# A change to a kernel

A Trainium2 kernel in Tile. Each change is traced through the code before it is run; then its result is given, and at the end why.

## The inputs

From the reference program:

~~~python
D_MODEL = 1024
BATCH = 1
SEQ = 128
DEPTH = 2
DEC_BATCH = 1
DEC_SEQ = 256
PAST_LEN = 128
GRID_W = 64
H_A = 8
KV_A = 2
HD_A = 64
H_B = 8
NOPE_B = 64
ROPE_B = 32
VD_B = 64
KV_RANK = 256
D_RNN = 1024
RNN_BLOCKS = 8
RNN_BS = D_RNN // RNN_BLOCKS
RNN_CONV = 4
RNN_PAD = (2, 1)
RG_C = 8.0
D_FF = 2816
FFN_CONV = 3
FFN_PAD = (1, 1)
N_BRANCH = 3
Q_BLOCK = 128
ROPE_THETA = 10000.0
EPS = 1e-6
QA_W = H_A * HD_A
KA_W = KV_A * HD_A
QB_W = H_B * (NOPE_B + ROPE_B)
IN_SECTIONS = (QA_W, KA_W, KA_W, QB_W, KV_RANK, ROPE_B, D_RNN, D_RNN, N_BRANCH * D_MODEL)
IN_SPLITS = tuple(sum(IN_SECTIONS[:i + 1]) for i in range(len(IN_SECTIONS) - 1))
IN_WIDTH = sum(IN_SECTIONS)
kernel_name = 'hybrid_flow_gqa_mla_rglru_convffn_step'
~~~

The reference program's inputs, by name, type and shape:

~~~text
x_prompt: float32 [1, 128, 1024]
x_sample: float32 [1, 256, 1024]
c: float32 [1, 1024]
cache_gqa_k: float32 [1, 2, 128, 2, 64]
cache_gqa_v: float32 [1, 2, 128, 2, 64]
cache_mla_ckv: float32 [1, 2, 128, 256]
cache_mla_krope: float32 [1, 2, 128, 32]
state_rglru_fwd: float32 [1, 2, 1024]
state_rglru_bwd: float32 [1, 2, 1024]
c_ctx: float32 [1024]
w_ada: float32 [2, 1024, 6144]
b_ada: float32 [2, 6144]
g_pre_mix: float32 [2, 1024]
g_post_mix: float32 [2, 1024]
g_pre_ffn: float32 [2, 1024]
g_post_ffn: float32 [2, 1024]
w_in: float32 [2, 1024, 6944]
g_qa: float32 [2, 64]
g_ka: float32 [2, 64]
g_ckv: float32 [2, 256]
w_uk: float32 [2, 256, 512]
w_uv: float32 [2, 256, 512]
conv_rnn_w: float32 [2, 4, 1024]
conv_rnn_b: float32 [2, 1024]
w_rg: float32 [2, 2, 8, 128, 128]
b_rg: float32 [2, 2, 1024]
w_ig: float32 [2, 2, 8, 128, 128]
b_ig: float32 [2, 2, 1024]
lam: float32 [2, 2, 1024]
w_oa: float32 [2, 512, 1024]
w_ob: float32 [2, 512, 1024]
w_oc: float32 [2, 1024, 1024]
w_out: float32 [2, 1024, 1024]
w_up: float32 [2, 1024, 5632]
conv_ffn_w: float32 [2, 3, 5632]
conv_ffn_b: float32 [2, 5632]
w_down: float32 [2, 2816, 1024]
~~~

## The kernel

This version passes the check below. Parts that the changes do not touch are left out, as marked.

~~~python
import contextlib
import heapq
import concourse.bass as bass
import concourse.tile as tile
from concourse import mybir
F32 = mybir.dt.float32
F32R = mybir.dt.float32r
I32 = mybir.dt.int32
AF = mybir.ActivationFunctionType
ALU = mybir.AluOpType
AX = mybir.AxisListType
D = 1024
KD = D // 128
DEPTH = 2
# ... lines 15 to 17 left out
TOK = (0, 130, 258)
# ... lines 19 to 23 left out
NRAW, NW = 4, 4
NPEND = {"out": 8, "dn": 4}
BUDGET = {"kva": 2.5, "qa": 2.5, "xr": 2.0, "yr": 2.4, "wg": 1.2, "glw": 2.4, "ckr": 3.0, "qb": 3.0}
EVENTS = {"oc": 2, "qb": 1, "gl": 1, "oa": 1, "uk": 1}
C_QA, C_KA, C_VA, C_QB, C_CKV, C_KR, C_XR, C_YR, C_GL = 0, 512, 640, 768, 1536, 1792, 1824, 2848, 3872
MCOLS = (("gpm", 8), ("gpf", 8), ("bsh1", 8), ("bsc1", 8), ("bsh2", 8), ("bsc2", 8))
PCOLS = (("crw", 32), ("crb", 8), ("brg", 16), ("big", 16), ("st", 16), ("cfw", 132), ("cfb", 44))
def _offsets(cols):
    off, o = {}, 0
    for n, w in cols:
        off[n] = o
        o += w
# ... lines 36 to 48 stand in the diff
    for i, it in enumerate(items):
        out.append(it)
        while k < len(extra) and (k + 1) * n <= (i + 1) * len(extra):
            out.append(extra[k])
# ... lines 53 to 66 stand in the diff
        w1 += [("xr", l, a), ("xr", l, b), ("yr", l, a), ("yr", l, b),
               ("gl", l, 2, a), ("wg", l, a), ("gl", l, 2, b), ("wg", l, b)]
    s += fill(w1, ada(l, "gt1", "m2a") if l == 0 else [])
    s += [("ckr", l, k) for k in range(4)]
    s += [("qb", l, 0, k) for k in range(4)]
    s += [("oc", l, m) for m in range(KD)]
    s += [("uv", l), ("uk", l, 0)]
    am = []
    for m in range(KD):
        am += [("gl", l, 0, m), ("oa", l, m)]
    for i, it in enumerate(am):
# ... lines 78 to 83 left out
    for m in range(KD):
        bm += [("gl", l, 1, m), ("ob", l, m)]
    s += fill(bm, ada(l, "m2b"))
    s += [("out", l, k) for k in range(KD)]
    s += ada(l, "gt2") + [("norm2", l)]
# ... lines 89 to 91 left out
    s += fill(up, ada(l + 1, "m1a", "m1b", "gt1") if more else [])
    s += [("dn", l, k) for k in range(KF)]
    s += (ada(l + 1, "m2a") if more else []) + [("norm1", l + 1)]
# ... lines 95 to 99 left out
    return s
NO_UNIT = ("norm1", "norm2")
def units_of(items):
    offs, o = [], 0
    for it in items:
        if it[0] in NO_UNIT:
            continue
        offs.append((it, o))
# ... lines 108 to 114 stand in the diff
    TABLES = {AF.Exp: "e", AF.Tanh: "t", AF.Sigmoid: "s", AF.Sqrt: "q", AF.Gelu_apprx_tanh: "g"}
    TABLE, SWEEPS = 1283, 12
    def __init__(self):
        self.ops, self.mem, self.turns, self.bank, self.main, self.joined = [], {}, {}, {}, False, None
        self.table = self.last = None
    def engine(self, name, e):
        plan = self
        class Proxy:
            def __getattr__(self, method):
                f = getattr(e, method)
                return lambda *args, **kw: plan.add(name, method, f, args, kw)
# ... lines 126 to 148 left out
    def cost(self, eng, method, kw, outs, ins):
        n = self.size(outs[0])
        aps = sum(isinstance(kw.get(k), bass.AP) for k in ("scale", "bias", "scalar", "scalar1", "scalar2", "initial"))
        psum = any(a.space == bass.MemoryType.PSUM for a in outs + ins)
        if eng == "PE":
# ... lines 154 to 158 left out
        if eng == "ACT":
            return 0.833 * n + (50 if psum else 94) + 94 * aps + (95 if "accum_out" in kw else 0)
        if eng == "POOL":
# ... lines 162 to 166 left out
    def add(self, eng, method, f, args, kw):
        outs = [kw[k] for k in ("out", "accum_out") if kw.get(k) is not None]
# ... lines 169 to 173 left out
        if op is not None and op.calls:
            assert op.eng == eng
            op.calls.append((f, args, kw))
            op.dur += self.cost(eng, method, kw, outs, ins)
            self.depend(op, outs, ins)
            return
        if op is None:
            op = Op()
        op.i, op.eng, op.calls, op.after, op.before = len(self.ops), eng, [(f, args, kw)], [], {}
        op.dma, op.main = method == "dma_start", self.main
        op.dur = 4.0 * self.size(outs[0]) * 128 / self.DMA_RATE if op.dma else self.cost(eng, method, kw, outs, ins)
        op.slow = eng == "ACT" and any(isinstance(kw.get(k), bass.AP) for k in ("scale", "bias"))
        self.ops.append(op)
# ... lines 187 to 195 left out
    def behind(self, op, i, wait):
        if i != op.i:
            if i not in op.before:
                self.ops[i].after.append(op.i)
            op.before[i] = wait or op.before.get(i, False)
    def depend(self, op, outs, ins):
        before = {}
        for write, aps in ((False, ins), (True, outs)):
            for ap in aps:
                self.touch(op.i, ap, write, before)
                if ap.space == bass.MemoryType.PSUM:
                    for b in {g // 512 for r in self.spans(ap)[0] for g in r}:
                        turns = self.turns.get(b, [])
                        before.update({i: True for i, e in turns if e != op.eng})
                        self.turns[b] = [t for t in turns if t[1] == op.eng] + [(op.i, op.eng)]
        for i in before:
            self.behind(op, i, True)
        if op.eng == "PE":
# ... lines 214 to 218 left out
    def join(self):
        self.joined = Op()
        self.joined.calls = None
        yield
        self.joined = None
    def touch(self, me, ap, write, before):
        runs, p0, p1 = self.spans(ap)
        mem = self.mem.setdefault(ap.tensor.name, {})
        for a, b in runs:
            for g in range(a // self.GRAIN, b // self.GRAIN + 1):
                ga, gb = max(a, g * self.GRAIN), min(b, g * self.GRAIN + self.GRAIN - 1)
                keep = []
                for e in mem.get(g, ()):
                    o, w, x, y, q0, q1 = e
                    if (write or w) and x <= gb and ga <= y and q0 < p1 and p0 < q1:
                        before[o] = True
                        if write and ga <= x and y <= gb and p0 <= q0 and q1 <= p1:
# ... lines 236 to 239 left out
    def lag(self, p, s):
        if p.dma:
            return self.DMA_LAT
        if not s.before[p.i] or p.eng == s.eng == "PE":
            return 0
        return 275 if s.eng == "PE" else 200 if p.eng == "PE" else 200 if s.slow else 135
    def sweep(self, rank, back):
        ops = self.ops
        free, future, ready = {}, {}, {}
        for op in ops:
            op.left, op.at = len(op.after if back else op.before), 0.0
            if op.eng not in free:
                free[op.eng], future[op.eng], ready[op.eng] = 0.0, [], []
            if not op.left:
                heapq.heappush(future[op.eng], (0.0, op.i))
        start, todo = [0.0] * len(ops), len(ops)
        while todo:
# ... lines 257 to 260 left out
            op = ops[heapq.heappop(ready[e])[1]]
            start[op.i] = t
            free[e] = t + op.dur
            for i in (op.before if back else op.after):
                s = ops[i]
                s.at = max(s.at, free[e] + (self.lag(s, op) if back else self.lag(op, s)))
                s.left -= 1
                if not s.left:
                    heapq.heappush(future[s.eng], (s.at, i))
            todo -= 1
        end = max(free.values())
        return [end - start[op.i] - op.dur for op in ops] if back else start, end
    def order(self):
        ops = self.ops
        now, rank = 0.0, [None] * len(ops)
        for op in ops:
            if op.eng == "PE":
                if True:
                    rank[op.i] = now
                now += op.dur
        for op in reversed(ops):
            late = now if rank[op.i] is None else rank[op.i]
            for i in op.after:
                late = min(late, rank[i] - op.dur - self.lag(op, ops[i]))
            rank[op.i] = late
# ... lines 286 to 295 stand in the diff
            f(*args, **kw)
    def emit(self):
        for op in self.order():
            self.issue(op)
def trunk(tc, I, O, depth=DEPTH):
    nc = tc.nc
    with tc.tile_pool(name="sb", bufs=1) as sb, tc.tile_pool(name="ps", bufs=1, space=bass.MemoryType.PSUM) as pp:
        def t(name, shape, dtype=F32):
            return sb.tile([128] + shape, dtype, name=name)
        B = dict(
            PS=pp.tile([128, 8, 512], F32, name="PS"),
            FA=t("FA", [13344]), RA=t("RA", [19040], F32R), HH=t("HH", [KD, NT], F32R), HL=t("HL", [KD, NT], F32R),
            RAW=t("RAW", [NRAW, WIDTH]), WH=t("WH", [NW, WIDTH], F32R), WL=t("WL", [NW, WIDTH], F32R),
            PARM=t("PARM", [DEPTH, NMOD]), PAR=t("PAR", [NPAR]), GV=t("GV", [384]), CST=t("CST", [512]),
            CS=t("CS", [KD, 32]), MOD=t("MOD", [DEPTH, 4, 2, KD]), GEV=t("GEV", [256]), RG=t("RG", [2, DEPTH * 16]),
            NST=t("NST", [16]), SM=t("SM", [256]), XS=tc.dram_tile([3, 128, D], F32, name="x_spill"),
            AS=tc.dram_tile([2 * DEPTH, 128, 256], F32, name="a_spill"))
        plan = Plan()
        _emit(plan, plan.engine("POOL", nc.gpsimd), plan.engine("DVE", nc.vector), plan.engine("ACT", nc.scalar),
              plan.engine("PE", nc.tensor), plan.engine("SP", nc.sync), I, O, depth, B)
        with tc.manual_schedule():
            plan.emit()
def _emit(plan, G, V, A, PE, SP, I, O, depth, B):
    PS, FA, RA, HH, HL, RAW, WH, WL = (B[k] for k in ("PS", "FA", "RA", "HH", "HL", "RAW", "WH", "WL"))
    PARM, PAR, GV, CST, CS, MOD, GEV, RG, NST, SM, XS, AS = (
        B[k] for k in ("PARM", "PAR", "GV", "CST", "CS", "MOD", "GEV", "RG", "NST", "SM", "XS", "AS"))
# ... lines 322 to 332 left out
    def fa(o, *shape):
        return view(FA, o, shape)
# ... lines 335 to 338 left out
    OCH, OCL = ra(0, KD, NT), ra(3088, KD, NT)
    OAH, OAL = ra(6176, 4, NT), ra(7720, 4, NT)
    OBH, OBL = ra(9264, 4, NT), ra(10808, 4, NT)
# ... lines 342 to 351 left out
    P = fa(0, 896)
    PT = [fa(896 + 896 * i, 896) for i in range(3)]
    TG = [fa(3584, NT), fa(3970, NT)]
    TMP = fa(4356, NT)
    T3 = [[[fa(386 * (6 * i + 3 * d + q), NT) for q in range(3)] for d in range(2)] for i in range(2)]
    ACC = fa(4742, KD, NT)
    SCR = [fa(7830, 512), fa(8342, 512)]
    QA = fa(8854, 3, 512)
    VA = fa(10390, 4, 128)
    VB = fa(8854, 4, 512)
    KA = fa(10902, 3, 128)
    CKC = fa(11286, 128)
    U = [fa(11414, NT), fa(11800, NT)]
    YG = [fa(o, NT) for o in (12186, 12572, 7830, 8216)]
    KRT = fa(7830, 512)
    CKS = fa(8342, 2, 128)
    RT = fa(8598, 128)
    CKV = fa(10902, 3, 256)
    KR = fa(11670, 3, 32)
    QB = fa(11766, 3, 384)
    EV = fa(12958, 256)
    X = fa(0, 3, D)
    JUNK = fa(3072, 512)
# ... lines 375 to 383 stand in the diff
    PR = fa(7058, NT)
    LAM = fa(11414, DEPTH * 16)
    IDN = CST[:, 0:128]
    TAB_A = CST[:, 128:384].rearrange("p (t s d) -> p t s d", t=2, s=2)
    TAB_B = CST[:, 384:512].rearrange("p (t s d) -> p t s d", t=2, s=2)
    def par(name, i):
        o = POFF[name] + i
        return PAR[:, o:o + 1]
    SMN = 248
    HALF = SM[:, SMN:SMN + 8]
    smo = [0]
    def small(n):
        if smo[0] + n > SMN:
# ... lines 397 to 400 left out
    def split(hi, lo, src):
        A.activation(out=hi, in_=src, func=AF.Copy)
        V.tensor_tensor(out=lo, in0=src, in1=f(hi), op=ALU.subtract)
# ... lines 404 to 407 left out
    def rsq_many(v, n):
        y, xh, t = small(n), small(n), small(n)
        V.tensor_scalar(out=y.bitcast(I32), in0=v.bitcast(I32), scalar1=-0.5, scalar2=float(0x5F3759DF),
                        op0=ALU.mult, op1=ALU.add)
        V.tensor_scalar(out=xh, in0=v, scalar1=-0.5, scalar2=None, op0=ALU.mult)
        for _ in range(3):
            V.tensor_tensor(out=t, in0=y, in1=y, op=ALU.mult)
            V.tensor_tensor(out=t, in0=t, in1=xh, op=ALU.mult)
            V.scalar_tensor_tensor(out=y, in0=t, scalar=1.5, in1=y, op0=ALU.add, op1=ALU.mult)
        return y
    items = all_items(depth)
    units, _ = units_of(items)
    nu = len(units)
    where = {}
    for n, it in enumerate(items):
        where[it] = n
    uidx = {u: i for i, (u, _) in enumerate(units)}
    spare = {}
    for l in range(depth):
        for k, o in enumerate((6176, 12352, 14400, 8224, 10272)):
            spare[uidx["out", l, k]] = (o, where["ob", l, 1 + 2 * k if k < 3 else KD - 1])
        spare[uidx["dn", l, KF - 4]] = (16984, where["dn", l, KF - 8])
    order = [i for i, (u, _) in enumerate(units) if u[0] != "ada" and i not in spare]
    sidx = {i: j for j, i in enumerate(order)}
    def freed(i):
        u = units[i][0]
        n = {"out": KD, "dn": KF}.get(u[0])
        if n and u[2] >= n - NPEND[u[0]]:
            u = (u[0], u[1], n - 1)
        return where[u]
    need, soon = [], 0
    begin, later = {}, {}
    for i, (u, _) in enumerate(units):
        if u in FIRST:
            begin[i] = fa(FIRST[u], WIDTH)
        elif u[0] == "ada" and u[2:] in LATER and (u[1] or u[2] == "gt2"):
            begin[i] = fa(LATER[u[2:]], WIDTH)
# ... lines 445 to 451 stand in the diff
        else:
            need.append((where[u] - 2, i))
    dorder = [i for _, i in sorted(need)]
    dpos = {i: d for d, i in enumerate(dorder)}
    sorder = [i for i in dorder if i in sidx or i in spare]
    ring = {"dma": 0, "split": 0, "used": 0, "sdone": 0, "item": -1}
    done, ready = [False] * nu, [False] * nu
    def place(i):
# ... lines 460 to 462 left out
        return WH[:, sidx[i] % NW], WL[:, sidx[i] % NW]
    def raw(i):
        return RAW[:, dpos[i] % NRAW]
    def fetch(i, dst):
        u, off = units[i]
        w = unit_width(u)
        SP.dma_start(out=dst[:, 0:w], in_=I["wstream"][off:off + 128 * w].rearrange("(p w) -> p w", p=128))
    def feed():
        moved = True
        while moved:
            moved = False
            d = ring["dma"]
            if d < len(dorder) and (d < NRAW or done[dorder[d - NRAW]]):
                fetch(dorder[d], RAW[:, d % NRAW])
                ring["dma"] += 1
                moved = True
            j = ring["split"]
            if j < len(sorder) and dpos[sorder[j]] < ring["dma"]:
                i = sorder[j]
                if ring["item"] >= spare[i][1] if i in spare else sidx[i] < ring["sdone"] + NW:
                    w = unit_width(units[i][0])
                    wh, wl = place(i)
                    split(wh[:, 0:w], wl[:, 0:w], raw(i)[:, 0:w])
                    done[i] = ready[i] = True
                    ring["split"] += 1
                    moved = True
    def take():
# ... lines 490 to 496 left out
        assert dpos[i] < ring["dma"]
# ... lines 498 to 510 left out
    def mm3(out, lh, ll, rh, rl, start, stop):
        with plan.join():
            PE.matmul(out, lhsT=lh, rhs=rh, start=start, stop=False)
            PE.matmul(out, lhsT=lh, rhs=rl, start=False, stop=False)
            PE.matmul(out, lhsT=ll, rhs=rh, start=False, stop=stop)
    def fm(out, wh, wl, xh, xl, nk):
        wh = wh[:, 0:nk * 128].rearrange("p (k m) -> p k m", k=nk)
        wl = wl[:, 0:nk * 128].rearrange("p (k m) -> p k m", k=nk)
        plan.main = True
        for k in range(nk):
            mm3(out, wh[:, k], wl[:, k], xh[:, k], xl[:, k], k == 0, k == nk - 1)
        plan.main = False
    def tm(outs, wh, wl, k, w0, n, xh, xl, start, stop, tiles=(0, 1, 2)):
        plan.main = True
        for t in tiles:
            c0 = TOK[t]
            mm3(outs[t], xh[:, k, c0:c0 + 128], xl[:, k, c0:c0 + 128], wh[:, w0:w0 + n], wl[:, w0:w0 + n], start, stop)
        plan.main = False
    def start_constants():
        SP.dma_start(out=X[:, 0], in_=I["x0"][:, 0])
        A.dma_start(out=CS[:, :, 0:2], in_=I["cc"])
        SP.dma_start(out=X[:, 1], in_=I["x0"][:, 1])
        SP.dma_start(out=X[:, 2], in_=I["x0"][:, 2])
        A.dma_start(out=CST, in_=I["cst"])
        A.dma_start(out=PARM, in_=I["parm"])
        SP.dma_start(out=LAM, in_=I["lam"])
        V.memset(CS[:, :, 2:32], 0.0)
        V.memset(HALF, -0.5)
        V.memset(f(HH[:, :, 128:130]), 0.0)
        V.memset(f(HL[:, :, 128:130]), 0.0)
        sg = small(16).rearrange("p (k i) -> p k i", k=KD)
        A.activation(out=sg, in_=CS[:, :, 0:2], func=AF.Tanh, scale=0.5)
        V.scalar_tensor_tensor(out=sg, in0=sg, scalar=1.0, in1=CS[:, :, 0:2], op0=ALU.add, op1=ALU.mult)
        V.tensor_scalar(out=CS[:, :, 0:2], in0=sg, scalar1=0.5, scalar2=None, op0=ALU.mult)
        for n in ("gpm", "gpf"):
            g = PARM[:, :, MOFF[n]:MOFF[n] + 8]
            V.tensor_scalar(out=g, in0=g, scalar1=32.0, scalar2=None, op0=ALU.mult)
    def rnn_constants():
        n = DEPTH * 16
        lam = LAM
        x, k, z, s, s2, q = (fa(11414 + n * (1 + i), n) for i in range(6))
        V.tensor_scalar(out=x, in0=lam, scalar1=-1.0, scalar2=None, op0=ALU.mult)
        V.tensor_tensor(out=x, in0=x, in1=lam, op=ALU.min)
        V.tensor_scalar(out=x, in0=x, scalar1=-87.0, scalar2=None, op0=ALU.max)
        V.tensor_scalar(out=s.bitcast(I32), in0=x, scalar1=-1.4426950408889634, scalar2=None, op0=ALU.mult)
        V.tensor_copy(k, s.bitcast(I32))
        V.scalar_tensor_tensor(out=x, in0=k, scalar=0.693359375, in1=x, op0=ALU.mult, op1=ALU.add)
        V.scalar_tensor_tensor(out=x, in0=k, scalar=-2.12194440e-4, in1=x, op0=ALU.mult, op1=ALU.add)
        fact = [1.0]
        for n in range(1, 11):
            fact.append(fact[-1] * n)
        V.tensor_scalar(out=z, in0=x, scalar1=1.0 / fact[10], scalar2=1.0 / fact[9], op0=ALU.mult, op1=ALU.add)
        for n in range(8, -1, -1):
            V.tensor_tensor(out=z, in0=z, in1=x, op=ALU.mult)
            V.tensor_scalar(out=z, in0=z, scalar1=1.0 / fact[n], scalar2=None, op0=ALU.add)
        V.tensor_scalar(out=s.bitcast(I32), in0=k, scalar1=-8388608.0, scalar2=127.0 * 8388608.0, op0=ALU.mult, op1=ALU.add)
        V.tensor_tensor(out=z, in0=z, in1=s, op=ALU.mult)
        V.tensor_scalar(out=s, in0=z, scalar1=2.0, scalar2=None, op0=ALU.add)
        V.reciprocal(out=s, in_=s)
        V.tensor_tensor(out=s, in0=s, in1=z, op=ALU.mult)
        V.tensor_tensor(out=s2, in0=s, in1=s, op=ALU.mult)
        V.tensor_scalar(out=q, in0=s2, scalar1=1.0 / 17, scalar2=1.0 / 15, op0=ALU.mult, op1=ALU.add)
        for n in (13, 11, 9, 7, 5, 3, 1):
            V.tensor_tensor(out=q, in0=q, in1=s2, op=ALU.mult)
            V.tensor_scalar(out=q, in0=q, scalar1=1.0 / n, scalar2=None, op0=ALU.add)
        V.tensor_tensor(out=q, in0=q, in1=s, op=ALU.mult)
        V.tensor_scalar(out=x, in0=lam, scalar1=0.0, scalar2=None, op0=ALU.min)
        V.scalar_tensor_tensor(out=x, in0=q, scalar=-2.0, in1=x, op0=ALU.mult, op1=ALU.add)
        V.tensor_scalar(out=RG[:, 0], in0=x, scalar1=-4.0, scalar2=None, op0=ALU.mult)
        V.tensor_scalar(out=RG[:, 1], in0=x, scalar1=8.0, scalar2=None, op0=ALU.mult)
    ada_bank = {"b": 7}
# ... lines 582 to 587 stand in the diff
                          start=k == 0, stop=k == KD - 1)
        if k < KD - 1:
            return
        if part in ("gt1", "gt2"):
            V.tensor_copy(GEV, PS[:, b, 0:256])
            return
        sub, g = int(part[1]) - 1, "ab".index(part[2])
        V.tensor_copy(EV, PS[:, b, 0:256])
        pt = PS[:, b, 256:512]
        for h in range(2):
            PE.transpose(pt[:, 128 * h:128 * h + 128], EV[:, 128 * h:128 * h + 128], IDN)
        for i in range(2):
            src = pt.rearrange("p (h j r) -> p r j h", h=2, j=4)[:, i]
            for c, n in ((0, "bsh%d"), (1, "bsc%d")):
                dst = MOD[:, l, 2 * sub + c, i, 4 * g:4 * g + 4]
                o = MOFF[n % (sub + 1)] + 4 * g
                V.tensor_tensor(out=dst.rearrange("p (j h) -> p j h", h=2), in0=src[:, 2 * c:2 * c + 2],
                                in1=PARM[:, l, o:o + 4].rearrange("p (j h) -> p j h", h=2), op=ALU.add)
                if c:
                    o = MOFF["gpm" if sub == 0 else "gpf"] + 4 * g
                    V.scalar_tensor_tensor(out=dst, in0=dst, scalar=1.0, in1=PARM[:, l, o:o + 4], op0=ALU.add, op1=ALU.mult)
    def alpha_build(l, which):
        r = 2 * l + which
        bg, al = ROW[0][:, 0:512], ROW[0][:, 512:768]
        A.dma_start(out=bg, in_=I["rows"][r])
        V.tensor_tensor(out=al, in0=GEV, in1=bg[:, 0:256], op=ALU.add)
        V.scalar_tensor_tensor(out=al, in0=al, scalar=32.0, in1=bg[:, 256:512], op0=ALU.mult, op1=ALU.mult)
        A.dma_start(out=AS[r], in_=al)
        for i in range(2):
            A.dma_start(out=AL[:, i].rearrange("p (j n) -> p j n", j=4),
# ... lines 618 to 620 left out
    def rstd(ss, eps):
        v = small(1)
        V.tensor_scalar(out=v, in0=ss[:, 0:1], scalar1=ss[:, 1:2], scalar2=D * eps, op0=ALU.add, op1=ALU.add)
        return rsq_few(v, 1)
    def prenorm_stat(t, xn=None):
        xn = XN[t % 2] if xn is None else xn
        ss = small(2)
        for h, x in enumerate(halves(X[:, t])):
            A.activation(out=JUNK, in_=x, func=AF.Square, accum_out=ss[:, h:h + 1])
        rs = rstd(ss, EPS)
        (x0, x1), (n0, n1) = halves(X[:, t]), halves(xn)
        V.tensor_scalar(out=n0, in0=x0, scalar1=rs, scalar2=None, op0=ALU.mult)
        A.activation(out=n1, in_=x1, func=AF.Copy, scale=rs)
    def prenorm_T(t, half, xn=None, b=None):
        if xn is None:
# ... lines 636 to 651 stand in the diff
        c0 = TOK[t]
        split(HH[:, 4 * half:4 * half + 4, c0:c0 + 128], HL[:, 4 * half:4 * half + 4, c0:c0 + 128], tmp)
    def post_half(t, h, ss):
        src = PS[:, 2 * t + h]
        A.activation(out=JUNK, in_=src, func=AF.Square, accum_out=ss[:, h:h + 1])
        V.tensor_tensor(out=halves(ROW[t % 2])[h], in0=src, in1=halves(AL[:, 0 if t == 0 else 1])[h], op=ALU.mult)
    def post_rest(t, ss, factor):
        rs = rstd(ss, factor * EPS)
        for x, p in zip(halves(X[:, t]), halves(ROW[t % 2])):
            V.scalar_tensor_tensor(out=x, in0=p, scalar=rs, in1=x, op0=ALU.mult, op1=ALU.add)
    def rope(src, tmp, heads, dim, tab):
        q = dim // 4
        s4 = src.rearrange("p h (g s d) -> p h g s d", g=2, s=2)
        t4 = tmp.rearrange("p h (g s d) -> p h g s d", g=2, s=2)
# ... lines 666 to 670 left out
        V.tensor_tensor(out=src, in0=src, in1=tab[:, 0].unsqueeze(1).to_broadcast([128, heads, dim]), op=ALU.mult)
        V.tensor_tensor(out=src, in0=src, in1=tmp, op=ALU.add)
    def headnorm(banks, dst, heads, g):
# ... lines 674 to 676 left out
        def stat(t):
            if t == 0:
                st["ss"] = small(n)
            sc = SCR[t % 2][:, 0:w]
            A.activation(out=sc, in_=PS[:, banks[t], 0:w], func=AF.Square)
            V.tensor_reduce(out=st["ss"][:, t * heads:(t + 1) * heads], in_=sc.rearrange("p (h d) -> p h d", h=heads),
                            axis=AX.X, op=ALU.add)
        def rs():
            v = small(n)
            V.tensor_scalar(out=v, in0=st["ss"], scalar1=1.0 / 64, scalar2=EPS, op0=ALU.mult, op1=ALU.add)
            st["rs"] = rsq_many(v, n) if n > 8 else rsq_few(v, n)
        def scale(t):
            d = dst[:, t].rearrange("p (h d) -> p h d", h=heads)
# ... lines 690 to 692 left out
        def rot(t):
            d = dst[:, t].rearrange("p (h d) -> p h d", h=heads)
            rope(d, SCR[t % 2][:, 0:w].rearrange("p (h d) -> p h d", h=heads), heads, 64, TAB_A[:, t - 1])
        c = heads / 8.0
        return ([(0.3 + 0.4 * c, lambda t=t: stat(t)) for t in range(3)] + [(1.2 + c, rs)]
                + [(0.2 + 1.2 * c, lambda t=t: scale(t)) for t in range(3)]
                + [(0.7 + 1.5 * c, lambda t=t: rot(t)) for t in (1, 2)])
    def to_feature(src, rows, dst_h, dst_l, b, cols):
        for t in range(3):
            PE.transpose(PS[0:rows, b, 128 * t:128 * t + 128], src(t), IDN)
        for s0, n, d0 in cols:
            split(dst_h[0:rows, d0:d0 + n], dst_l[0:rows, d0:d0 + n], PS[0:rows, b, s0:s0 + n])
    KEYCOLS = ((0, 128, 0), (128, 256, 256))
    att = {}
    def att_scores(qh, ql, kh, kl, r0, rows, scale):
        r = slice(r0, r0 + rows)
        for o, q, k0, n in ((PS[:, 3, 0:384], 128, 128, 384), (PS[:, 3, 384:512], 0, 0, 128), (PS[:, 4, 0:384], 256, 128, 384)):
            mm3(o, qh[r, q:q + 128], ql[r, q:q + 128], kh[r, k0:k0 + n], kl[r, k0:k0 + n], True, True)
        mx, sm = small(3), small(3)
        V.tensor_reduce(out=mx[:, 0:2], in_=PS[:, 3:5, 0:384], axis=AX.X, op=ALU.max)
        V.tensor_reduce(out=mx[:, 2:3], in_=PS[:, 3, 384:512], axis=AX.X, op=ALU.max)
        V.tensor_scalar(out=mx, in0=mx, scalar1=-scale, scalar2=None, op0=ALU.mult)
        for i, (o, p0, n) in enumerate(((PS[:, 3, 0:384], 0, 384), (PS[:, 4, 0:384], 512, 384), (PS[:, 3, 384:512], 384, 128))):
            A.activation(out=P[:, p0:p0 + n], in_=o, func=AF.Exp, scale=scale, bias=mx[:, i:i + 1], accum_out=sm[:, i:i + 1])
        att["sm"] = sm
    def att_norm():
        rc = small(3)
        V.reciprocal(out=rc, in_=att["sm"])
        for i, (p0, n) in enumerate(((0, 384), (512, 384), (384, 128))):
# ... lines 722 to 729 left out
        A.activation(out=PT[n % 3], in_=flat[:, 0:896], func=AF.Copy)
# ... lines 731 to 741 left out
        for c0, n_ in ((0, 128), (130, 256)):
# ... lines 743 to 772 left out
    def conv_rnn(m, b):
        u = U[m % 2]
        w = [par("crw", 8 * j + m) for j in range(4)]
        A.activation(out=u, in_=PS[:, b, 0:NT], func=AF.Identity, scale=w[2], bias=par("crb", m))
        for d0, s0, n, j in ((2, 0, 384, 0), (1, 0, 385, 1), (0, 1, 385, 3)):
            V.scalar_tensor_tensor(out=u[:, d0:d0 + n], in0=PS[:, b, s0:s0 + n], scalar=w[j], in1=u[:, d0:d0 + n],
                                   op0=ALU.mult, op1=ALU.add)
        split(UH[m % 2], UL[m % 2], u)
    def gates(m, wh, wl):
        for d in range(2):
            for q in range(2):
# ... lines 784 to 786 left out
                A.activation(out=T3[m % 2][d][q], in_=PS[:, b, 0:NT], func=AF.Sigmoid,
                             bias=par("brg" if q == 0 else "big", 8 * d + m))
    def rnn_first(l, m):
        def tanh():
            for d in range(2):
                a, i_, c_ = T3[m % 2][d]
                o = 16 * l + 8 * d + m
                A.activation(out=c_, in_=a, func=AF.Tanh, scale=RG[:, 0, o:o + 1])
                V.tensor_tensor(out=i_, in0=i_, in1=U[m % 2], op=ALU.mult)
        return [(1.2, tanh, ("first", m))]
    def rnn_exp(l, m):
        for d in range(2):
            a = T3[m % 2][d][0]
            o = 16 * l + 8 * d + m
            A.activation(out=a, in_=a, func=AF.Exp, scale=RG[:, 1, o:o + 1])
    def rnn_rest(l, g):
        ms = (2 * g, 2 * g + 1)
        def roots(m):
            for d in range(2):
                A.activation(out=T3[m % 2][d][2], in_=T3[m % 2][d][2], func=AF.Sqrt)
        def scan(m, d):
            a, i_, c_ = T3[m % 2][d]
            V.scalar_tensor_tensor(out=c_, in0=a, scalar=1.0, in1=c_, op0=ALU.add, op1=ALU.mult)
            V.tensor_tensor(out=i_, in0=i_, in1=c_, op=ALU.mult)
            for c0, n, init in ((0, 128, 0.0), (130, 256, par("st", 8 * d + m))):
                x = [ap[:, c0:c0 + n] if d == 0 else ap[:, c0:c0 + n][:, ::-1] for ap in (c_, a, i_)]
                V.tensor_tensor_scan(out=x[0], data0=x[1], data1=x[2], initial=init, op0=ALU.mult, op1=ALU.add)
            V.tensor_copy(NST[:, 8 * d + m:8 * d + m + 1], c_[:, 127:128] if d == 0 else c_[:, 0:1])
        def finish(m):
            hf, hb = T3[m % 2][0][2], T3[m % 2][1][2]
            V.tensor_tensor(out=hf, in0=hf, in1=hb, op=ALU.add)
            V.tensor_tensor(out=hf, in0=hf, in1=YG[m % 4], op=ALU.mult)
            split(OCH[:, m], OCL[:, m], hf)
# ... lines 820 to 824 left out
    def conv_ffn(c, b, y):
        w = [par("cfw", 44 * j + c) for j in range(3)]
        A.activation(out=y, in_=PS[:, b, 0:NT], func=AF.Identity, scale=w[1], bias=par("cfb", c))
        V.scalar_tensor_tensor(out=y[:, 1:NT], in0=PS[:, b, 0:NT - 1], scalar=w[0], in1=y[:, 1:NT], op0=ALU.mult, op1=ALU.add)
        V.scalar_tensor_tensor(out=y[:, 0:NT - 1], in0=PS[:, b, 1:NT], scalar=w[2], in1=y[:, 0:NT - 1], op0=ALU.mult, op1=ALU.add)
# ... lines 830 to 839 left out
            pop()
    def drain_side():
        step(1e9)
    def drain_events():
        while events:
            for e in events.pop(0):
                e()
    def do(it):
# ... lines 848 to 868 stand in the diff
            last_tile(l, 1)
            gbank["list"] = (0, 1, 2, 3, 4, 5)
            ada_bank["b"] = 7
        elif kind == "kva":
            k0 = it[2]
            if k0 == 0:
                SP.dma_start(out=PAR, in_=I["par"][l])
                SP.dma_start(out=GV, in_=I["gv"][l])
                SP.dma_start(out=VA[:, 1], in_=I["cv"][l])
# ... lines 878 to 887 stand in the diff
                def kt():
                    to_feature(lambda t: KA[:, t], 128, KAH, KAL, 6, KEYCOLS)
                    split(KAH[:, 128:256], KAL[:, 128:256], CKC)
                side.append((0.9, va))
                side.extend(headnorm((0, 1, 2), KA, 2, GV[:, 64:128]))
                side.append((1.5, kt))
                side.append((0.0, lambda: SP.dma_start(out=O["nv"][l], in_=VA[:, 0])))
        elif kind == "qa":
            k0 = it[2]
            wh, wl = take()
            for kk in range(2):
                k = 2 * k0 + kk
                tm([PS[:, b] for b in (3, 4, 5)], wh, wl, k, 512 * kk, 512, HH, HL, k == 0, k == KD - 1)
            if k0 == 3:
                gbank["list"] = (0, 1, 2, 6, 3, 4, 5)
                side.extend(headnorm((3, 4, 5), QA, 8, GV[:, 0:64]))
                side.append((0.0, lambda: SP.dma_start(out=O["nk"][l], in_=KA[:, 0]), "hn"))
        elif kind == "xr":
# ... lines 906 to 911 left out
            fm(PS[:, b, 0:NT], wh, wl, HH, HL, KD)
            conv_rnn(it[2], b)
        elif kind == "yr":
# ... lines 915 to 919 left out
            fm(PS[:, b, 0:NT], wh, wl, HH, HL, KD)
            A.activation(out=YG[it[2] % 4], in_=PS[:, b, 0:NT], func=AF.Gelu_apprx_tanh)
# ... lines 922 to 928 left out
        elif kind == "ckr":
            k0 = it[2]
            if k0 == 0:
                gbank["list"] = (0, 1, 2)
                def load():
                    A.dma_start(out=CKS, in_=I["ccT"][l])
                    A.dma_start(out=KRT[64:96, 128:256], in_=I["ckrT"][l])
                side.append((0.0, load))
            wh, wl = take()
            for kk in range(2):
                k = 2 * k0 + kk
                tm([PS[:, b, 0:288] for b in (0, 1, 2)], wh, wl, k, 288 * kk, 288, HH, HL, k == 0, k == KD - 1)
            if k0 == 3:
                st = {}
                def stat():
                    st["ss"] = small(3)
                    for t in range(3):
                        A.activation(out=P[:, 0:256], in_=PS[:, t, 0:256], func=AF.Square, accum_out=st["ss"][:, t:t + 1])
                        A.activation(out=KR[:, t], in_=PS[:, t, 256:288], func=AF.Copy)
                    v = small(3)
                    V.tensor_scalar(out=v, in0=st["ss"], scalar1=1.0 / 256, scalar2=EPS, op0=ALU.mult, op1=ALU.add)
# ... lines 950 to 956 left out
                def ckt(c):
                    to_feature(lambda t: CKV[:, t, 128 * c:128 * c + 128], 128, CKH[:, c], CKL[:, c], 6 + c, KEYCOLS)
                    split(CKH[:, c, 128:256], CKL[:, c, 128:256], CKS[:, c])
                def krt():
                    for t in range(3):
                        PE.transpose(PS[0:32, 6, 128 * t:128 * t + 128], KR[:, t], IDN)
# ... lines 963 to 972 left out
        elif kind == "qb":
            g, k0 = it[2], it[3]
# ... lines 975 to 1018 left out
        elif kind in ("oc", "oa", "ob"):
# ... lines 1020 to 1022 left out
            xh, xl, nk = {"oc": (OCH, OCL, 8), "oa": (OAH, OAL, 4), "ob": (OBH, OBL, 4)}[kind]
# ... lines 1024 to 1028 left out
            dst, tg = (ACC[:, m], ACC[:, m]) if kind == "oc" else (TMP, TG[stt["tgi"] % 2])
# ... lines 1030 to 1036 left out
        elif kind in ("out", "dn"):
# ... lines 1038 to 1044 left out
            if k == n - 1:
                pend = stt["pend"]
                stt["pend"] = []
                nl, sub = (l, 1) if kind == "out" else (l + 1, 0)
                more = kind == "out" or l + 1 < depth
                factor = 4.0 if kind == "out" else 1.0
                if len(pend) > NW:
                    ring_first = pend[KD - 3:] + pend[:KD - 3]
                for t in range(3):
                    ss = small(2)
                    seq = ring_first if len(pend) > NW and t == 2 else pend
                    first, last = (seq[0][0] if len(pend) == n else None), seq[-1][0]
                    if len(pend) > NW and t == 2:
                        for kk, wh, wl in seq[:3]:
                            for hf in range(2):
                                tm({t: PS[:, 2 * t + hf]}, wh, wl, kk, 512 * hf, 512, xh, xl, kk == first, False, (t,))
                        seq = seq[3:]
                    for hf in range(2):
                        for kk, wh, wl in seq:
                            tm({t: PS[:, 2 * t + hf]}, wh, wl, kk, 512 * hf, 512, xh, xl, kk == first, kk == last, (t,))
                        post_half(t, hf, ss)
                    if t and more:
                        for half in range(2):
                            prenorm_T(t - 1, half)
                        for half in range(2):
                            prenorm_evac(nl, sub, t - 1, half)
                    post_rest(t, ss, factor)
                    if kind == "dn":
                        if l + 1 == depth:
                            SP.dma_start(out=O["y"][t], in_=X[:, t])
                        else:
                            A.dma_start(out=XS[t], in_=X[:, t])
# ... lines 1077 to 1079 left out
        elif kind == "gat":
# ... lines 1081 to 1085 left out
            fm(PS[:, b, 0:NT], wh, wl, HH, HL, KD)
            conv_ffn(KF + j, b, GY[j % 2])
            A.activation(out=GE[j % 2], in_=GY[j % 2], func=AF.Gelu_apprx_tanh)
        elif kind == "val":
# ... lines 1090 to 1092 left out
            fm(PS[:, b, 0:NT], wh, wl, HH, HL, KD)
# ... lines 1094 to 1096 left out
            split(ACH[:, j], ACL[:, j], PR)
# ... lines 1098 to 1100 left out
        ring["item"] = where[it]
# ... lines 1102 to 1107 left out
        if name in EVENTS and (kind != "qb" or it[2:] == (1, 0)):
            for _ in range(EVENTS[name]):
                if events:
                    for e in events.pop(0):
                        e()
    def last_tile(l, sub):
        for half in range(2):
            prenorm_T(2, half)
        for half in range(2):
# ... lines 1117 to 1131 stand in the diff
    kind, l = u[0], u[1]
    def cols(w, c, k0, nk):
        return w[128 * k0:128 * (k0 + nk)][:, c].reshape(nk, 128, -1).transpose(1, 0, 2)
    def fmaj(w, c0, nk):
# ... lines 1136 to 1141 stand in the diff
        sub, g = int(u[2][1]) - 1, "ab".index(u[2][2])
# ... lines 1143 to 1149 stand in the diff
        return cols(w, np.r_[C_CKV:C_XR], 2 * u[2], 2)
    if kind == "qb":
        return cols(w, np.r_[C_QB + 384 * u[2]:C_QB + 384 * u[2] + 384], 2 * u[3], 2)
    if kind == "xr":
        return fmaj(w, C_XR + 128 * u[2], 8)
    if kind == "yr":
        return fmaj(w, C_YR + 128 * u[2], 8)
    if kind == "gl":
        return fmaj(w, C_GL + D * u[2] + 128 * u[3], 8)
    if kind == "wg":
        return np.stack([a["w_rg"][l, 0, u[2]], a["w_ig"][l, 0, u[2]], a["w_rg"][l, 1, u[2]], a["w_ig"][l, 1, u[2]]], 1)
    if kind == "uv":
        return cols(a["w_uv"][l], np.r_[0:512], 0, 2)
# ... lines 1163 to 1179 left out
def _tables(np):
    n = np.arange(LAT)
    out = []
    for dim in (64, 32):
        q = dim // 4
        inv = (np.float32(10000.0) ** (-np.arange(q, dtype=np.float32) / np.float32(q))).astype(np.float32)
        ar = (n // GRID_W).astype(np.float32)[:, None] * inv
        ac = (n % GRID_W).astype(np.float32)[:, None] * inv
        cr, sr, cc, sc = np.cos(ar), np.sin(ar), np.cos(ac), np.sin(ac)
        cos = np.concatenate([cr, cr, cc, cc], 1)
        sin = np.concatenate([-sr, sr, -sc, sc], 1)
        t = np.stack([cos, sin], 1).astype(np.float32)
        out.append(t.reshape(2, 128, 2 * dim).transpose(1, 0, 2).reshape(128, 4 * dim))
    return out
def layout(inputs, depth=DEPTH):
    import numpy as np
    a = {k: np.asarray(v) for k, v in inputs.items()}
    units, total = units_of(all_items(depth))
    ws = np.empty((total,), np.float32)
    for u, off in units:
        n = 128 * unit_width(u)
        ws[off:off + n] = np.ascontiguousarray(_pack_unit(np, a, u)).reshape(-1)
    x = np.concatenate([a["x_prompt"][0], a["x_sample"][0]], 0)
    def fcol(v, n):
        return v.reshape(-1, n, 128).transpose(2, 0, 1).reshape(128, -1)
    parm = np.empty((128, DEPTH, NMOD), np.float32)
    par = np.empty((DEPTH, 128, NPAR), np.float32)
    for l in range(DEPTH):
        ba = a["b_ada"][l].reshape(6, D)
        vals = dict(gpm=a["g_pre_mix"][l], gpf=a["g_pre_ffn"][l], bsh1=ba[0], bsc1=ba[1], bsh2=ba[3], bsc2=ba[4],
                    crw=a["conv_rnn_w"][l], crb=a["conv_rnn_b"][l], brg=a["b_rg"][l], big=a["b_ig"][l],
                    st=np.stack([a["state_rglru_fwd"][0, l], a["state_rglru_bwd"][0, l]]),
                    cfw=a["conv_ffn_w"][l], cfb=a["conv_ffn_b"][l])
        for name, w in MCOLS:
            parm[:, l, MOFF[name]:MOFF[name] + w] = fcol(vals[name], 8)
        for name, w in PCOLS:
            par[l, :, POFF[name]:POFF[name] + w] = fcol(vals[name], 44 if name[:2] == "cf" else 8)
    ta, tb = _tables(np)
    gv = np.empty((DEPTH, 128, 384), np.float32)
    for l in range(DEPTH):
        gv[l] = np.concatenate([a["g_qa"][l], a["g_ka"][l], a["g_ckv"][l]])[None]
    rows = np.zeros((DEPTH * 2, 4, 32, 2, 256), np.float32)
    for l in range(DEPTH):
        for w in range(2):
            rows[2 * l + w, :, 0:2, 0] = a["b_ada"][l].reshape(6, 4, 1, 256)[2 + 3 * w]
# ... lines 1225 to 1263 left out
~~~

## The check

Each version is built for the chip and then run in the instruction-level simulator with its race detector on. The run must end, and the outputs must be finite and agree with the reference within bounds. A version can fail by a data race, a semaphore race, a deadlock, NaN or inf, wrong values, a read of memory that it has not written, or a refusal by the build. The simulator fills memory that was never written with NaN and refuses most reads of bytes that still belong to an earlier tile. Tile gives a tile its slot at its first write; tiles of one tag take their slots in the order in which the code first writes them, while other ready work may be reordered; a deadlock over slots is found when the kernel is built.

## Change 1, to the kernel above

~~~diff
--- before.py
+++ after.py
@@ -36,13 +36,14 @@
     return off, o
 MOFF, NMOD = _offsets(MCOLS)
 POFF, NPAR = _offsets(PCOLS)
-B1, B2 = 8, 8
-FIRST = {("ada", 0, "m1a", k): o for k, o in enumerate((3584, 7814, 10390))}
-FIRST.update({("ada", 0, "m1b", k): o for k, o in enumerate((0, 1024, 3584, 2048, 5766, 6790, 7814, 4742))})
+QUARTERS = ("q0", "q1", "q2", "q3")
+FIRST = {("ada", 0, q, k): o for q, places in zip(QUARTERS, (
+    (3584, 7814, 8854, 10390), (0, 1024, 3584, 7814), (8854, 2048, 0, 1024), (3584, 7814, 8854, 2048))) for k, o in enumerate(places)}
 LATER = {(p, k): o for p in ("gt2", "m2a") for k, o in ((0, 3584), (1, 4742))}
-EARLY = (("kva", 0, 0), ("qa", 0, 0), ("qa", 0, 1))
 def unit_width(u):
     kind = u[0]
+    if u[:2] == ("kva", 0):
+        return 512
     return {"kva": 1024, "qa": 1024, "ckr": 576, "qb": 768, "uk": 256, "wg": 512, "oa": 512, "ob": 512}.get(kind, 1024)
 def fill(items, extra):
     out, n, k = [], len(items), 0
@@ -53,14 +54,15 @@
             k += 1
     return out + extra[k:]
 def ada(l, *parts):
-    return [("ada", l, p, k) for p in parts for k in range(KD)]
+    return [("ada", l, p, k) for p in parts for k in range(4 if p in QUARTERS else KD)]
 def layer_items(l):
     more = l + 1 < DEPTH
     s = [("kva", l, k) for k in range(2)] + [("qa", l, k) for k in range(4)]
     if l == 0:
-        b = ada(0, "m1b")
-        s = (ada(0, "m1a") + [("kva", 0, 0)] + b[:B1] + [("qa", 0, 0)] + b[B1:B2] + [("qa", 0, 1)] + b[B2:]
-             + [("norm1", 0), ("kva", 0, 1), ("qa", 0, 2), ("qa", 0, 3)])
+        ada(0, "q0") + [("norm1", 0, 0)]
+        for q in range(1, 4):
+            s += [("kva", 0, q - 1)] + ada(0, QUARTERS[q]) + [("qa", 0, q - 1), ("norm1", 0, q)]
+        s += [("kva", 0, 3), ("qa", 0, 3)]
     w1 = []
     for a in range(0, KD, 2):
         b = a + 1
@@ -108,7 +110,7 @@
         o += 128 * unit_width(it)
     return offs, o
 class Op:
-    __slots__ = ("i", "eng", "calls", "dur", "dma", "main", "slow", "before", "after", "at", "left")
+    __slots__ = ("i", "eng", "calls", "dur", "dma", "main", "slow", "before", "after", "at", "left", "start")
 class Plan:
     GRAIN = 128
     DMA_LAT, DMA_RATE = 2000, 360.0
@@ -286,10 +288,12 @@
         best = None
         for n in range(self.SWEEPS):
             start, end = self.sweep(rank, False)
+            print('sweep', n, end)
             if best is None or end < best[0]:
                 best = (end, start)
             rank, _ = self.sweep([-s for s in start], True)
         start = best[1]
+        for op in ops: op.start = start[op.i]
         return sorted(ops, key=lambda op: (start[op.i], op.i))
     def issue(self, op):
         for f, args, kw in op.calls:
@@ -375,9 +379,9 @@
     AL = fa(7830, 2, D)
     ROW = [fa(9878, D), fa(5766, D)]
     XN = [fa(10902, D), fa(6790, D)]
-    HT = [fa(11926, D), fa(4742, D)]
+    HT = fa(11926, D)
     TBANK = ((0, 1), (2, 3), (4, 5))
-    XN0, XT0 = fa(4742, 3, D), fa(8854, 3, 512)
+    XN0 = fa(4742, 3, D)
     VY = [fa(4742 + 386 * i, NT) for i in range(2)]
     GY = [fa(5514 + 386 * i, NT) for i in range(2)]
     GE = [fa(6286 + 386 * i, NT) for i in range(2)]
@@ -445,7 +449,7 @@
             later.setdefault(("out", u[1], 0) if u[2] == "gt2" else ("dn", u[1] - 1, 0), []).append(i)
         elif i in sidx:
             j = sidx[i]
-            soon = max(soon, freed(order[j - NW]) if j >= NW else where[("kva", 0, 0)] - 1 if u in EARLY else where[u] - 1)
+            soon = max(soon, freed(order[j - NW]) if j >= NW else where[u] - 1)
             need.append((soon, i))
         elif i in spare:
             need.append((spare[i][1], i))
@@ -582,6 +586,26 @@
     def ada_unit(l, part, k):
         w, _ = take()
         b = ada_bank["b"]
+        if part in QUARTERS:
+            with plan.join():
+                for kk in range(2 * k, 2 * k + 2):
+                    for j in range(4):
+                        o = 512 * (kk % 2) + 128 * j
+                        PE.matmul(PS[32 * j:32 * j + 32, b, 0:128], lhsT=CS[:, kk, :], rhs=w[:, o:o + 128],
+                                  start=kk == 0, stop=kk == KD - 1)
+            if k == 3:
+                f0 = 2 * QUARTERS.index(part)
+                V.tensor_copy(EV[:, 0:128], PS[:, b, 0:128])
+                PE.transpose(PS[:, b, 128:256], EV[:, 0:128], IDN)
+                src = PS[:, b, 128:256].rearrange("p (c h r) -> p r c h", c=2, h=2)
+                for i in range(2):
+                    for c in range(2):
+                        dst = MOD[:, l, c, i, f0:f0 + 2]
+                        o = MOFF[("bsh1", "bsc1")[c]] + f0
+                        V.tensor_tensor(out=dst, in0=src[:, i, c], in1=PARM[:, l, o:o + 2], op=ALU.add)
+                    o = MOFF["gpm"] + f0
+                    V.scalar_tensor_tensor(out=dst, in0=dst, scalar=1.0, in1=PARM[:, l, o:o + 2], op0=ALU.add, op1=ALU.mult)
+            return
         with plan.join():
             for j in range(4):
                 PE.matmul(PS[32 * j:32 * j + 32, b, 0:256], lhsT=CS[:, k, :], rhs=w[:, 256 * j:256 * j + 256],
@@ -636,16 +660,15 @@
             xn, b = XN[t % 2], TBANK[t][half]
         for k in range(4):
             PE.transpose(PS[:, b, 128 * k:128 * k + 128], xn[:, 512 * half + 128 * k:512 * half + 128 * k + 128], IDN)
-    def prenorm_evac(l, sub, t, half, b=None, act=None):
-        b = TBANK[t][half] if b is None else b
-        act = half == 1 if act is None else act
+    def prenorm_evac(l, sub, t, half):
+        b = TBANK[t][half]
         i = 0 if t == 0 else 1
-        tmp = HT[t % 2 if act and half == 0 else 0][:, 512 * half:512 * half + 512].rearrange("p (k n) -> p k n", k=4)
+        tmp = HT[:, 512 * half:512 * half + 512].rearrange("p (k n) -> p k n", k=4)
         for k in range(4):
             sc = MOD[:, l, 2 * sub + 1, i, 4 * half + k:4 * half + k + 1]
             sh = MOD[:, l, 2 * sub, i, 4 * half + k:4 * half + k + 1]
             src = PS[:, b, 128 * k:128 * k + 128]
-            if not act:
+            if half == 0:
                 V.tensor_scalar(out=tmp[:, k], in0=src, scalar1=sc, scalar2=sh, op0=ALU.mult, op1=ALU.add)
             else:
                 A.activation(out=tmp[:, k], in_=src, func=AF.Identity, scale=sc, bias=sh)
@@ -848,21 +871,24 @@
         kind, l = it[0], it[1]
         if kind == "ada":
             ada_unit(l, it[2], it[3])
-            if it[2] == "m1a" and l == 0 and it[3] == KD - 1:
-                for t in range(3):
-                    prenorm_evac(0, 0, t, 0, 3 + t, t == 1)
+            if it[2] in QUARTERS[:3] and it[3] == 3:
+                q = QUARTERS[QUARTERS.index(it[2]) + 1]
                 for i in begin:
-                    if units[i][0][2] == "m1b":
+                    if units[i][0][2] == q:
                         fetch(i, begin[i])
         elif kind == "norm1":
             if l == 0:
+                f0 = 2 * it[2]
                 for t in range(3):
-                    i = 0 if t == 0 else 1
-                    tmp = XT0[:, t].rearrange("p (k n) -> p k n", k=4)
-                    for k in range(4):
-                        V.tensor_scalar(out=tmp[:, k], in0=tmp[:, k], scalar1=MOD[:, 0, 1, i, 4 + k:5 + k],
-                                        scalar2=MOD[:, 0, 0, i, 4 + k:5 + k], op0=ALU.mult, op1=ALU.add)
-                    split(HH[:, 4:8, TOK[t]:TOK[t] + 128], HL[:, 4:8, TOK[t]:TOK[t] + 128], tmp)
+                    i, c0 = 0 if t == 0 else 1, TOK[t]
+                    tmp = XN0[:, t, 128 * f0:128 * f0 + 256].rearrange("p (k n) -> p k n", k=2)
+                    for k in range(2):
+                        sc, sh = (MOD[:, 0, c, i, f0 + k:f0 + k + 1] for c in (1, 0))
+                        if t == 1:
+                            A.activation(out=tmp[:, k], in_=tmp[:, k], func=AF.Identity, scale=sc, bias=sh)
+                        else:
+                            V.tensor_scalar(out=tmp[:, k], in0=tmp[:, k], scalar1=sc, scalar2=sh, op0=ALU.mult, op1=ALU.add)
+                    split(HH[:, f0:f0 + 2, c0:c0 + 128], HL[:, f0:f0 + 2, c0:c0 + 128], tmp)
             elif l < depth:
                 last_tile(l, 0)
         elif kind == "norm2":
@@ -878,10 +904,11 @@
                 SP.dma_start(out=CKC, in_=I["ckT"][l])
                 ada_bank["b"] = 7
             wh, wl = take()
-            for kk in range(4):
-                k = 4 * k0 + kk
+            nk = unit_width(it) // 256
+            for kk in range(nk):
+                k = nk * k0 + kk
                 tm([PS[:, b, 0:256] for b in (0, 1, 2)], wh, wl, k, 256 * kk, 256, HH, HL, k == 0, k == KD - 1)
-            if k0 == 1:
+            if k == KD - 1:
                 def va():
                     for t, kt in ((0, 0), (1, 2), (2, 3)):
                         A.activation(out=VA[:, kt], in_=PS[:, t, 128:256], func=AF.Copy)
@@ -1117,15 +1144,16 @@
             prenorm_evac(l, sub, 2, half)
     start_constants()
     for i in begin:
-        if units[i][0][2] == "m1a":
+        if units[i][0][2] == "q0":
             fetch(i, begin[i])
     feed()
     rnn_constants()
     for t in range(3):
         prenorm_stat(t, XN0[:, t])
-        prenorm_T(t, 1, XN0[:, t], t)
-        A.activation(out=XT0[:, t], in_=PS[:, t], func=AF.Copy)
-        prenorm_T(t, 0, XN0[:, t], 3 + t)
+        for half in range(2):
+            prenorm_T(t, half, XN0[:, t], 2 * t + half)
+        for half in range(2):
+            A.activation(out=XN0[:, t, 512 * half:512 * half + 512], in_=PS[:, 2 * t + half], func=AF.Copy)
     for it in items:
         do(it)
 def _pack_unit(np, a, u):
@@ -1136,6 +1164,9 @@
         return w[:, c0:c0 + 128].reshape(nk, 128, 128).transpose(1, 0, 2)
     pair = np.concatenate([np.r_[64 * p:64 * p + 64, 64 * (p + 4):64 * (p + 4) + 64] for p in range(4)])
     if kind == "ada":
+        if u[2] in QUARTERS:
+            r = a["w_ada"][l, 256 * u[3]:256 * u[3] + 256].reshape(2, 128, 6, 4, D // 4).transpose(1, 0, 2, 3, 4)
+            return r[:, :, 0:2, QUARTERS.index(u[2])]
         r = a["w_ada"][l, 128 * u[3]:128 * u[3] + 128].reshape(128, 6, 2, D // 2)
         if u[2][0] == "g":
             return r[:, 3 * int(u[2][2]) - 1]
@@ -1143,7 +1174,8 @@
         return r[:, 3 * sub:3 * sub + 2, g]
     w = a["w_in"][l]
     if kind == "kva":
-        return cols(w, np.r_[C_KA:C_QB], 4 * u[2], 4)
+        nk = unit_width(u) // 256
+        return cols(w, np.r_[C_KA:C_QB], nk * u[2], nk)
     if kind == "qa":
         return cols(w, C_QA + pair, 2 * u[2], 2)
     if kind == "ckr":
~~~

### Trace

1. Hunks in order.
 - Tables: `FIRST` is rekeyed from m1a/m1b to q0..q3 with four places each in FA; `EARLY`, `B1` and `B2` go; layer-0 kva units become 512 wide.
 - `ada`: four units per quarter.
 - `layer_items`: the layer-0 head is rebuilt.
 - `Op.start` slot and a print in `order`.
 - `HT` becomes one buffer and `XT0` goes.
 - `soon` loses the `EARLY` arm.
 - `ada_unit` gains a quarter branch (PS bank `ada_bank`, EV, MOD).
 - `prenorm_evac` loses `b` and `act`.
 - `do`: fetch trigger for the next quarter, and norm1 per quarter.
 - kva: loop count from the unit width.
 - Tail: q0 fetch and prologue copies into XN0 through banks 0 to 5.
 - Packing for quarters and for kva.

2. Plan hunk. `op.start` is assigned and the name is in `__slots__`, so the assignment is legal. The print only writes text. Nothing on the chip changes.

3. Quarter matmul layout. Packing reshapes 256 rows to (2, 128, 6, 4, 256), then transposes to (128, 2, 6, 4, 256) and takes `[:, :, 0:2, q]`, giving [128, 2, 2, 256] = 1024 per partition. `o = 512 * (kk % 2) + 128 * j`: for k=0, kk=0 takes 0, 128, 256, 384 and kk=1 takes 512 to 896; for k=3, kk=6, 7 repeats the same offsets. Block j lands at partition 32j, with c=j//2 and h=j%2. After the transpose, column 32j+r fits `"p (c h r)"`. Does `src[:, i, c]` hold two columns for `f0:f0+2`? Yes, over h. The layout is right and the operands are legal: the DVE reads PSUM with one PSUM input, and fp32 goes out to SBUF.

4. `dst` after the inner loop is the c=1 view, so the gpm scaling hits the scale entry, as intended. `HT = fa(11926, D)` ends at 12950, before EV at 12958. The remaining `prenorm_evac` calls printed pass four arguments.

5. kva. Layer 0: nk=2, so k0=0..3 covers k=0..7, and packing uses `nk * u[2], nk`. Layer 1: width 1024, nk=4, k0=0..1. The end test `k == KD - 1` fires at k0=3 and k0=1 respectively. This agrees on both sides, provided the item list carries those units once each and in order.

6. So the item list for l=0 comes next. Before the branch: `s = [("kva", l, k) for k in range(2)] + [("qa", l, k) for k in range(4)]`. Inside: `ada(0, "q0") + [("norm1", 0, 0)]`. Is this value stored anywhere? The removed line began with `s = (`; the new one has no target, so it is an expression that is computed and dropped. Then `s +=` appends to the old list. By hand: index 0 kva0, 1 kva1, 2-5 qa0..qa3, 6 kva0 again, 7-10 q1, 11 qa0, 12 norm1(0,1), 13 kva1, 14-17 q2, 18 qa1, 19 norm1(0,2), 20 kva2, 21-24 q3, 25 qa2, 26 norm1(0,3), 27 kva3, 28 qa3. There are no q0 units and no norm1(0,0).

7. Does Python stop on the duplicates? `where` and `uidx` keep the last index, while `units`, `order` and `sidx` go by position. The first `soon` values are 5, 12, 12, 17, 17, 17, 17, 18, 25, 28, which stay monotone. The first gt1 ada unit sits at item 31 with need 29, behind the weights at 28. `feed` admits four raw slots and splits while `sidx[i] < ring["sdone"] + NW`, so units 0 to 3 are ready before item 0. `layout` uses the same `units_of`, so stream offsets agree. The body of `take` is mostly left out; the printed assert `dpos[i] < ring["dma"]` looks satisfied. No build refusal follows from the printed lines.

8. Item 0 at run: kva0 calls `tm(..., HH, HL, k == 0, ...)` for k=0, 1. `mm3` reads `xh[:, k, c0:c0 + 128]` with c0=0, 130, 258. Who has written those columns? `start_constants` writes only `HH[:, :, 128:130]` and `HL[:, :, 128:130]`. The prologue now writes XN0 and not HH. The first HH split in the item list is at item 12, for f0=2. So the matmul at k=0 reads HH[:, 0, 0:128], which nothing has written.

9. Can the planner move a writer ahead? `touch` takes accesses in code order, so a later split over the same bytes is placed behind the read. Moreover HH[:, 0:2] belongs to f0=0, whose norm1 was dropped; in layer 0 no printed line ever writes it outside the pad columns. The read is unwritten on every schedule. The tiles themselves were first written by the memsets, so they have slots and the build has no absent tile to refuse here.

10. Other consequences. The fetch of q1 hangs on `it[2] in QUARTERS[:3] and it[3] == 3` for q0, and q0 never runs, so `begin` places 0, 1024, 3584 and 7814 for q1 are never loaded. Place 3584 to 4608 lies between JUNK's end at 3584 and XN0 at 4742, so unless an unseen line fills it, the q1 matmul meets unwritten bytes too. MOD entries f0=0, 1 of layer 0 stay unwritten. The first qa3 (item 5) queues the store of `KA[:, 0]` to `O["nk"]` before the kva group has finished; when it issues depends on side lines left out. All of these come after item 0 in code order.

11. Races. All new accesses go through `plan.add`, `touch` and the bank turns, so order on shared bytes and banks is recorded. Nothing printed opens an unordered pair or a semaphore cycle.

12. Weighing. The dropped list head is certain and is met by the first projection matmuls, which read HH and HL bytes no instruction has filled. Since the simulator fills such bytes with NaN, the same fault could be reported as NaN on the way, which is the nearest rival. The forecast is failure by a read of never-written memory, with NaN as the second reading and a builder assertion in unseen lines third.

Verdict before the run: it reads memory that it has not written, or goes out of bounds (chance of passing: 2 in 100).

### Result

The version read memory that it had not written, or went out of bounds.

~~~text
RuntimeError: Attempt to read data for sbuf tensor FA_62 (id: 6) accessed memory that's uninitialized
~~~

## Trying a fix

Step 6 found the dropped `ada(0, "q0")` list; step 10 gives the `FA` consequence: q1's unfetched place 3584. `FA_62` (id: 6) fits that rather than step 8's `HH`; the message prints no offset. The head must be assigned to `s`, replacing the generic list.

~~~diff
--- before.py
+++ after.py
@@ -60,5 +60,5 @@
     s = [("kva", l, k) for k in range(2)] + [("qa", l, k) for k in range(4)]
     if l == 0:
-        ada(0, "q0") + [("norm1", 0, 0)]
+        s = ada(0, "q0") + [("norm1", 0, 0)]
         for q in range(1, 4):
             s += [("kva", 0, q - 1)] + ada(0, QUARTERS[q]) + [("qa", 0, q - 1), ("norm1", 0, q)]
~~~

With the assignment, q0 is fetched at the tail and its last unit fetches q1; each norm1 writes the two `HH` and `HL` chunks before the kva and qa units that read them. Layer 0 then has four kva and four qa units, once each. The remaining risk is bank reuse around the side work now queued at kva3, whose stepping code is partly left out; accesses still pass through `touch`, so a pass is likely. Chance of passing: 90 in 100.

The patched version passed the check.

The run confirms the restored head as the cure: the patched version, which was not run on a chip, passes and keeps the quarter scheme without added order. It does not show which `FA` read was refused: the early `O["nk"]` store was a candidate beside 3584. Only the diagnostic `print` and `Op.start` are left to tidy.

## Why change 1 failed

The deciding rule is in the check: a read needs an earlier write, and dependency tracking can order a read only behind writes that the code has recorded, by an item or by the lines ahead of the items. Before the change, `s = (ada(0, "m1a") + ...` assigned the rebuilt list, so the ada units and their fetches existed. On a chip, stale bytes would serve as weights, and the first projections would use `HH` that was never normalised.

The trace in hindsight. The forecast was right. Step 6 decided it, and step 10 listed the `FA` consequences.

Step 12 is false where it says that the dropped head "is met by the first projection matmuls". Those matmuls do read unwritten `HH`, but the message names `FA`; code order was taken for issue order, though `order` sorts by planned start.

Step 9 is false: "in layer 0 no printed line ever writes it outside the pad columns". `prenorm_evac(nl, sub, t - 1, half)` and `last_tile(l, 1)` write HH[:, 0:4] in layer 0, though long after item 0.

The result settles the doubt between unwritten memory and NaN. Step 7 rested on the unseen body of `take`. The faults of steps 8 and 10 share one root, and the patched version has none of them.

To carry over. When a change rebuilds a work list, check that each new list is assigned, and walk the items from index 0 for missing and duplicate entries. Where the emitter reorders operations, do not infer from list order which of several unwritten reads is met first.
